# A change to a kernel

A Trainium2 kernel in Tile for eight cores. Each change is traced through the code before it is run; then its result is given, and at the end why.

## The inputs

From the reference program:

~~~python
D_MODEL = 2048
BATCH = 1
SEQ = 512
DEPTH = 1
CHUNK = 64
N_META = 16
FRONT_PAD = CHUNK - N_META
Q_BLOCK = 128
EPS = 1e-6
RET_WIDTH = D_MODEL // 2
RET_DV = 128
RET_HEADS = RET_WIDTH // RET_DV
RET_DK = 128
RET_QK = RET_HEADS * RET_DK
DIFF_WIDTH = D_MODEL // 2
DIFF_DH = 64
DIFF_DV = 2 * DIFF_DH
DIFF_HEADS = DIFF_WIDTH // DIFF_DV
DIFF_QK = DIFF_HEADS * 2 * DIFF_DH
MIX_WIDTH = RET_WIDTH + DIFF_WIDTH
IN_SIZES = [RET_QK, RET_QK, RET_WIDTH, RET_WIDTH, DIFF_QK, DIFF_QK, DIFF_WIDTH, DIFF_WIDTH]
IN_WIDTH = sum(IN_SIZES)
kernel_name = 'hymba_retention_diffattn_chunk_causal'
_drawn_inputs = setup_float32
def setup_float32(seed: int = 0) -> dict:
    key = jax.random.key(0)
    ks = jax.random.split(key, 13)
    f32 = jnp.float32
    return {
        'x': jax.random.normal(ks[0], (BATCH, SEQ, D_MODEL), f32),
        'meta_tokens': jax.random.normal(ks[1], (N_META, D_MODEL), f32),
        'norm_g': 1.0 + 0.01 * jax.random.normal(ks[2], (DEPTH, D_MODEL), f32),
        'w_in': jax.random.normal(ks[3], (DEPTH, D_MODEL, IN_WIDTH), f32) * D_MODEL ** -0.5,
        'w_out': jax.random.normal(ks[4], (DEPTH, MIX_WIDTH, D_MODEL), f32) * MIX_WIDTH ** -0.5,
        'ret_norm_g': 1.0 + 0.01 * jax.random.normal(ks[5], (DEPTH, RET_WIDTH), f32),
        'diff_norm_g': 1.0 + 0.01 * jax.random.normal(ks[6], (DEPTH, DIFF_WIDTH), f32),
        'lambda_q1': 0.1 * jax.random.normal(ks[7], (DEPTH, DIFF_DH), f32),
        'lambda_k1': 0.1 * jax.random.normal(ks[8], (DEPTH, DIFF_DH), f32),
        'lambda_q2': 0.1 * jax.random.normal(ks[9], (DEPTH, DIFF_DH), f32),
        'lambda_k2': 0.1 * jax.random.normal(ks[10], (DEPTH, DIFF_DH), f32),
        'final_norm_g': 1.0 + 0.01 * jax.random.normal(ks[11], (D_MODEL,), f32),
    }
def setup_float32(seed=0):
    import zlib
    import numpy as np
    out = dict(_drawn_inputs(seed))
    spreads = {}
    factors = {'norm_g': 5.747,
     'ret_norm_g': 55.812,
     'diff_norm_g': 64.0,
     'lambda_q1': 26.864,
     'lambda_k1': 41.952,
     'lambda_q2': 28.925,
     'lambda_k2': 43.862,
     'final_norm_g': 33.7}
    for name, (base, spread) in spreads.items():
        noise = np.random.default_rng([zlib.crc32(name.encode()), seed]).standard_normal(out[name].shape)
        drawn = base * np.exp(spread * noise) if base else spread * noise
        out[name] = __import__('jax').numpy.asarray(drawn.astype(out[name].dtype))
    for name, factor in factors.items():
        out[name] = (out[name] * factor).astype(out[name].dtype)
    return out
def setup_inputs():
    return {k: jnp.asarray(v).astype(jnp.bfloat16) for k, v in setup_float32(0).items()}
~~~

## The kernel

This version passes the check below.

~~~python
import numpy as np
import ml_dtypes
import concourse.bass as bass
from concourse import mybir
from concourse.libnrt import PhysicalAddress, logical_to_physical_core_id
from concourse.replica_groups import get_dma_mask_from_physical
BF = mybir.dt.bfloat16
U16 = mybir.dt.uint16
F32 = mybir.dt.float32
ACT = mybir.ActivationFunctionType
ALU = mybir.AluOpType
AX = mybir.AxisListType
D = 2048
KT = 16
NM = 16
PIECES = ((0, 2), (2, 4), (4, 8), (8, 12), (12, 14), (14, 16))
EPS = 1e-6
LAM_INIT = 0.8 - 0.6 * float(np.exp(-0.3 * 0))
NEG = -1e30
OCLIP = 2.0**66
OVER = 2.0**108
FSC = 2.0**-22
LMAX = 88.7
LAMCLIP = 2.0**115
def input_shard_spec():
    return {
        "x": (None, ("core_a", "core_b", "hbm"), None),
        "w_out": (None, None, ("core_a", "core_b", "hbm")),
        "ret_norm_g": (None, ("core_a", "core_b", "hbm")),
        "diff_norm_g": (None, ("core_a", "core_b", "hbm")),
        "final_norm_g": (("core_a", "core_b", "hbm"),),
    }
def _tables():
    bf = ml_dtypes.bfloat16
    p = np.arange(128)
    tab = np.zeros((8, 128, 1152), np.float32)
    lin = np.zeros((8, 2, 528), np.float32)
    pos = 48 + np.arange(528)
    for h in range(8):
        s8 = 2.0 ** (2 - h)
        t, s = p[:, None], p[None, :]
        c = np.where(s > t, -2.0 * s8 * (s - t), 0.0)
        c = np.where((t < 64) & (s >= 64), NEG, c)
        tab[h, :, :128] = c
        lg = np.log(np.float32(1.0 - 2.0 ** (-5.0 - h)))
        s, tt = p[:, None], np.arange(512)[None, :]
        dec = np.exp(lg * np.abs(tt - s)) * 128.0**-0.5
        dec = np.where((s >= 64) & (tt < 64), 0.0, dec)
        tab[h, :, 128:640] = dec
        tab[h, :NM, 640:] = np.exp(lg * ((64 + np.arange(512))[None, :] - (48 + np.arange(NM))[:, None])) * 128.0**-0.5
        lin[h, 0] = s8 * 64 * (pos // 64)
        lin[h, 1] = s8 * (pos % 64)
    return tab.astype(bf), lin.astype(bf)
def kernel(tc, ins, outs):
    nc = tc.nc
    out = outs[0]
    x, w_in, w_out = ins["x"], ins["w_in"], ins["w_out"]
    tab_np, lin_np = _tables()
    tab_d = nc.inline_tensor(tab_np, name="tab_const")
    lin_d = nc.inline_tensor(lin_np, name="lin_const")
    def after(inst, other, why):
        tc.add_manual_dep(inst.ins, other.ins.name, mybir.DependencyInfo(mybir.DependencyClass.Sync, mybir.DependencyReason.DATA), reason=why)
    with (
        tc.sbuf_pool(name="const", bufs=1) as cp,
        tc.sbuf_pool(name="work", bufs=3) as wk,
        tc.psum_pool(name="ptr", bufs=2) as ptr,
        tc.psum_pool(name="ppp", bufs=3) as ppp,
        tc.psum_pool(name="pat", bufs=3) as pat,
        tc.manual_schedule(),
    ):
        def psT(shape, nm, dt=BF):
            return ptr.tile(shape, dt, name=nm, tag="tr")
        def psP(shape, nm):
            return ppp.tile(shape, F32, name=nm, tag="pp")
        def psA(shape, nm):
            return pat.tile(shape, F32, name=nm, tag="at")
        xl = cp.tile([80, D], BF, name="xl")
        gv = cp.tile([16, 128], BF, name="gv")
        hgain = cp.tile([128, 2], BF, name="hgain")
        ws = {g: cp.tile([128, KT, 128], BF, name=f"w_{g}") for g in ("rq", "rk", "dq", "dk")}
        wv = cp.tile([128, KT, 256], BF, name="wv")
        wg = cp.tile([128, KT, 256], BF, name="wg")
        wo = cp.tile([128, KT, 256], BF, name="wo")
        tab = cp.tile([128, 1024], BF, name="tab")
        tabc = cp.tile([128, 128], BF, name="tabc")
        xa = cp.tile([64, 8, 256], BF, name="xa")
        xs = cp.tile([128, 4, 256], BF, name="xs")
        gfin = cp.tile([128, 256], BF, name="gfin")
        lqk = cp.tile([1, 4, 64], BF, name="lqk")
        qd0 = cp.tile([128, 512], BF, name="qd0")
        qd1 = cp.tile([128, 512], BF, name="qd1")
        kd0 = cp.tile([128, 528], BF, name="kd0")
        kd1 = cp.tile([128, 528], BF, name="kd1")
        xq = [cp.tile([128, k1 - k0, 528], BF, name=f"xq{q}") for q, (k0, k1) in enumerate(PIECES)]
        mineq = [cp.tile([128, k1 - k0, 64], BF, name=f"mineq{q}") for q, (k0, k1) in enumerate(PIECES)]
        rbc = cp.tile([128, 528], F32, name="rbc")
        rcol = cp.tile([128, 5], F32, name="rcol")
        rs2 = cp.tile([128, 1], F32, name="rs2")
        twin = cp.tile([64, 2, 64], F32, name="twin")
        dup = cp.tile([128, 64], BF, name="dup")
        rc8 = cp.tile([128, 8], F32, name="rc8")
        scl = cp.tile([128, 8, 2], F32, name="scl")
        rhl = cp.tile([128, 8], BF, name="rhl")
        dhl = cp.tile([128, 8, 64], BF, name="dhl")
        oneb = cp.tile([128, 128], BF, name="oneb")
        ev = [cp.tile([128, 8, 2, 128], BF, name=f"ev{i}") for i in range(4)]
        mine = [cp.tile([128, 2, 128], BF, name=f"mine{i}") for i in range(4)]
        fin = [cp.tile([128, 8, 260 if i == 3 else 258], U16, name=f"fin{i}") for i in range(4)]
        def wload(dst, sec, k0=0, k1=KT):
            src = w_in[0, k0 * 128:k1 * 128, bass.ds(pid * 128 + sec * 1024, 128)].rearrange("(k p) c -> p k c", p=128)
            return nc.sync.dma_start(out=dst, in_=src)
        nc.scalar.dma_start(out=xl[0:64, :], in_=x[0, :, :])
        nc.scalar.dma_start(out=gv[0:16, :], in_=ins["norm_g"][0, :].rearrange("(k p) -> k p", p=128))
        nc.scalar.dma_start(out=xl[64:80, :], in_=ins["meta_tokens"][:, :])
        idf = cp.tile([128, 128], F32, name="idf")
        idb = cp.tile([128, 128], BF, name="idb")
        onesf = cp.tile([128, 128], F32, name="onesf")
        mhalf = cp.tile([128, 2], F32, name="mhalf")
        vmT = cp.tile([128, 2, 128], BF, name="vmT")
        nc.gpsimd.memset(idf[:], 0.0)
        nc.gpsimd.affine_select(out=idf[:], in_=idf[:], compare_op=ALU.not_equal, fill=1.0, base=0, pattern=[[-1, 128]], channel_multiplier=1)
        groups = [list(range(8))]
        with tc.collective(replica_groups=groups, shared_outs=[t[:] for t in xq + ev + fin + [xa, rc8]], sems=16) as cc:
            here = pid = nc.partition_id()
            wload(ws["dq"][:, 0:8, :], 4, 0, 8)
            wload(ws["dk"][:, 0:4, :], 5, 0, 4)
            for j, nm in enumerate(("lambda_q1", "lambda_k1", "lambda_q2", "lambda_k2")):
                nc.sync.dma_start(out=lqk[:, j, :], in_=ins[nm][:, :])
            nc.scalar.preload_act_table(ACT.Exp)
            nc.vector.tensor_copy(out=idb[:], in_=idf[:])
            nc.vector.memset(mhalf[:], -0.5)
            nc.vector.memset(onesf[:], 1.0)
            nc.vector.memset(oneb[:], 1.0)
            nc.vector.tensor_copy(out=twin[:], in_=idf[0:64, 0:64].unsqueeze(1).to_broadcast([64, 2, 64]))
            nc.vector.tensor_tensor(out=dup[:], in0=idb[:, 0:64], in1=idb[:, 64:128], op=ALU.add)
            nc.vector.memset(kd1[0:64, :], 0.0)
            gT = cp.tile([128, 18], F32, name="gT")
            ssq = cp.tile([80, 1], F32, name="ssq")
            rs = cp.tile([80, 1], F32, name="rs")
            junk = cp.tile([80, D], BF, name="junk")
            nlam = cp.tile([128, 1], F32, name="nlam")
            dgx = cp.tile([80, 17], F32, name="dgx")
            acc = [psP([128, 512], "pj") for _ in range(3)] + [psA([128, 512], "pj")]
            def warm(n):
                for _ in range(n):
                    nc.tensor.matmul(acc[0][:, 0:128], lhsT=idb[:], rhs=idb[:], start=True, stop=True)
            warm(16)
            pg = psT([128, 16], "pg")
            nc.tensor.transpose(pg[:], gv[0:16, :], idb[0:16, 0:16])
            nc.vector.tensor_copy(out=gT[:, 0:16], in_=pg[:])
            nc.scalar.activation(out=junk[:], in_=xl[:], func=ACT.Square, accum_out=ssq[:])
            nc.vector.memset(dgx[:], 0.0)
            evq = []
            for q, (k0, k1) in enumerate(PIECES):
                n = k1 - k0
                if k0 % 4 == 0:
                    warm(6 * (k0 == 8))
                    pt = psT([128, 4, 64], "pt")
                    for k in range(k0, k0 + 4):
                        nc.tensor.transpose(pt[:, k - k0, :], xl[0:64, k * 128:(k + 1) * 128], idb[0:64, 0:64])
                o = k0 % 4
                gb = gT[:, k0:k1].unsqueeze(2).to_broadcast([128, n, 64])
                evq.append(nc.vector.tensor_tensor(out=mineq[q][:], in0=pt[:, o:o + n, :], in1=gb, op=ALU.mult))
            def send_x(q):
                inc = cc.remote_dma_broadcast_einops(xq[q][:, :, 16:528], mineq[q][:], remote_sem=cc.sems[q], repeat="R p k t -> S p k (R t)")
                cc.wait_inc(cc.sems[q], inc, acquire=[xq[q][:, :, 16:528]])
            for q in range(3):
                send_x(q)
            nc.vector.memset(qd1[0:64, :], 0.0)
            nc.vector.memset(qd1[0:2, :], 1.0)
            nc.gpsimd.tensor_scalar(out=rs[:], in0=ssq[:], scalar1=1.0 / D, scalar2=EPS, op0=ALU.mult, op1=ALU.add)
            nc.gpsimd.tensor_tensor(out=rs[:], in0=rs[:], in1=mhalf[0:80, 0:1], op=ALU.pow)
            diag = nc.vector.tensor_scalar(out=dgx[64:80, 0:16], in0=idf[64:80, 64:80], scalar1=rs[64:80, :], scalar2=None, op0=ALU.mult)
            nc.gpsimd.memset(rcol[:], 1.0)
            def meta():
                ptm = psT([128, 16, 16], "ptm")
                for k in range(KT):
                    nc.tensor.transpose(ptm[:, k, :], xl[64:80, k * 128:(k + 1) * 128], idb[64:80, 64:80])
                send_stats()
                send_x(3)
                for q, (k0, k1) in enumerate(PIECES):
                    gm = gT[:, k0:k1].unsqueeze(2).to_broadcast([128, k1 - k0, 16])
                    done = nc.vector.tensor_tensor(out=xq[q][:, :, 0:16], in0=ptm[:, k0:k1, :], in1=gm, op=ALU.mult)
                return done
            def lam():
                lneg = dgx[0:1, 16:17]
                lexp = cp.tile([1, 2], F32, name="lexp")
                lsum = cp.tile([1, 2], F32, name="lsum")
                ljunk = cp.tile([1, 64], F32, name="ljunk")
                for j in range(2):
                    nc.vector.scalar_tensor_tensor(out=ljunk[:], in0=lqk[:, 2 * j, :], scalar=1.0, in1=lqk[:, 2 * j + 1, :], op0=ALU.mult, op1=ALU.mult, accum_out=lsum[:, j:j + 1])
                nc.vector.tensor_scalar_min(out=lsum[:], in0=lsum[:], scalar1=LMAX)
                nc.scalar.activation(out=lexp[:], in_=lsum[:], func=ACT.Exp)
                nc.vector.scalar_tensor_tensor(out=lneg, in0=lexp[:, 1:2], scalar=-LAM_INIT, in1=lexp[:, 0:1], op0=ALU.add, op1=ALU.subtract)
                nc.vector.tensor_scalar(out=lneg, in0=lneg, scalar1=LAMCLIP, scalar2=-LAMCLIP, op0=ALU.min, op1=ALU.max)
            def spread():
                pr = psA([128, 17], "pr")
                nc.tensor.matmul(pr[:], lhsT=onesf[0:80, :], rhs=dgx[:], start=True, stop=True)
                done = nc.vector.tensor_copy(out=rbc[:, 0:16], in_=pr[:, 0:16])
                nc.vector.tensor_copy(out=nlam[:], in_=pr[:, 16:17])
                return done
            def send_stats():
                pr = psA([128, 1], "prs")
                nc.tensor.matmul(pr[:], lhsT=twin[:].rearrange("p a b -> p (a b)"), rhs=rs[0:64, :], start=True, stop=True)
                nc.vector.tensor_copy(out=rs2[:], in_=pr[:])
                inc = cc.remote_dma_broadcast_einops(rc8[:], rs2[:], remote_sem=cc.sems[6], repeat="R p o -> S p (R o)")
                cc.wait_inc(cc.sems[6], inc, acquire=[rc8[:]])
            def spread_x():
                nc.vector.tensor_copy(out=rhl[:], in_=rc8[:])
                nc.vector.tensor_tensor(out=rhl[64:128, :], in0=rc8[64:128, :], in1=rhl[64:128, :], op=ALU.subtract)
                nc.vector.tensor_tensor(out=dhl[:], in0=dup[:].unsqueeze(1).to_broadcast([128, 8, 64]), in1=rhl[:].unsqueeze(2).to_broadcast([128, 8, 64]), op=ALU.mult)
                pr = psA([128, 512], "prx")
                nc.tensor.matmul(pr[:], lhsT=oneb[:], rhs=dhl[:].rearrange("p r t -> p (r t)"), start=True, stop=True)
                nc.scalar.copy(out=rbc[:, 16:528], in_=pr[:])
                nc.vector.memset(qd0[64:128, :], 1.0)
                nc.vector.memset(scl[:], FSC * FSC)
            after(wload(ws["dk"][:, 4:8, :], 5, 4, 8), evq[2], "between the x quarters")
            wload(ws["dq"][:, 8:12, :], 4, 8, 12)
            rqT = cp.tile([128, 512], BF, name="rqT")
            rkT = cp.tile([128, 528], BF, name="rkT")
            def xcol(k, a, n):
                q = next(q for q, (k0, k1) in enumerate(PIECES) if k < k1)
                return xq[q][:, k - PIECES[q][0], a:a + n]
            QSPAN = ((16, 256), (272, 256))
            KSPAN = ((0, 272), (272, 256))
            def proj_T(ps, w, span, k0, k1):
                a, n = span
                for k in range(k0, k1):
                    mm = nc.tensor.matmul(ps[:, 0:n], lhsT=w[:, k, :], rhs=xcol(k, a, n), start=k == 0, stop=k == KT - 1)
                return mm
            def evac(dst, ps, p0, p1, span, c0):
                a, n = span
                nc.vector.tensor_tensor(out=dst[p0:p1, c0:c0 + n], in0=ps[p0:p1, 0:n], in1=rbc[p0:p1, a:a + n], op=ALU.mult)
            def evac2(dsts, ps, span, c0):
                a, n = span
                raw = cp.tile([128, n], F32, name=f"raw{c0}")
                nc.scalar.copy(out=raw[:], in_=ps[:, 0:n])
                for p0, dst in zip((0, 64), dsts):
                    nc.gpsimd.tensor_tensor(out=dst[p0:p0 + 64, c0:c0 + n], in0=raw[p0:p0 + 64, :], in1=rbc[p0:p0 + 64, a:a + n], op=ALU.mult)
            plan = [("dq", QSPAN[0]), ("dk", KSPAN[0]), ("dk", KSPAN[1]), ("dq", QSPAN[1])]
            for q, (k0, k1) in enumerate(PIECES):
                for p, m in {0: ((0, 0), (0, 3)), 1: ((1, 0), (1, 3), (0, 1), (0, 2), (1, 1), (1, 2))}.get(q, [(q, m) for m in (0, 3, 1, 2)]):
                    k0, k1 = PIECES[p]
                    if q == 3 and m == 1:
                        spread_x()
                    if q == 2 and m == 1:
                        sent = spread()
                        after(nc.gpsimd.memset(vmT[:], 0.0), sent, "behind the x exchange")
                        send_x(4)
                        after(wload(ws["dk"][:, 12:14, :], 5, 12, 14), sent, "behind the x exchange")
                        wload(ws["dq"][:, 14:16, :], 4, 14, 16)
                        wload(ws["dk"][:, 14:16, :], 5, 14, 16)
                    mm = proj_T(acc[m], ws[plan[m][0]], plan[m][1], k0, k1)
                    if q == 3 and m == 0:
                        after(nc.gpsimd.memset(vmT[:, :, 16:17], 0.0), mm, "behind the weights")
                        send_x(5)
                    if q == 3 and m == 3:
                        last = mm
                if q == 0:
                    cols = meta()
                    lam()
                    after(wload(ws["dk"][:, 8:12, :], 5, 8, 12), cols, "between the x quarters")
                    wload(ws["dq"][:, 12:14, :], 4, 12, 14)
                    nc.sync.dma_start(out=kd0[64:66, :], in_=lin_d[bass.ds(pid, 1), :, :].rearrange("o p f -> (o p) f"))
                    nc.sync.dma_start(out=kd1[0:2, :], in_=lin_d[bass.ds(pid, 1), :, :].rearrange("o p f -> (o p) f"))
            after(wload(ws["rk"][:, 0:2, :], 1, 0, 2), last, "behind the x exchange")
            wload(ws["rk"][:, 2:4, :], 1, 2, 4)
            wload(ws["rk"][:, 4:8, :], 1, 4, 8)
            nc.sync.dma_start(out=tabc[:], in_=tab_d[bass.ds(pid, 1), :, 0:128].rearrange("o p f -> (o p) f"))
            wload(ws["rk"][:, 8:12, :], 1, 8, 12)
            wload(ws["rk"][:, 12:16, :], 1, 12, 16)
            for k in (0, 8):
                wload(ws["rq"][:, k:k + 8, :], 0, k, k + 8)
            for k in (0, 8):
                wload(wv[:, k:k + 8, 0:128], 2, k, k + 8)
                wload(wv[:, k:k + 8, 128:256], 6, k, k + 8)
            nc.sync.dma_start(out=tab[:], in_=tab_d[bass.ds(pid, 1), :, 128:1152].rearrange("o p f -> (o p) f"))
            nc.sync.dma_start(out=hgain[:, 0:1], in_=ins["ret_norm_g"][0, :].rearrange("(p o) -> p o", o=1))
            nc.sync.dma_start(out=hgain[:, 1:2], in_=ins["diff_norm_g"][0, :].rearrange("(p o) -> p o", o=1))
            for h in range(2):
                nc.sync.dma_start(out=rcol[64 * h:64 * h + 64, 0:4], in_=rc8[0:64, h::2])
            nc.sync.dma_start(out=rcol[0:16, 4:5], in_=rs[64:80, :])
            wload(wg[:, :, 0:128], 3)
            wload(wg[:, :, 128:256], 7)
            nc.sync.dma_start(out=wo[:], in_=w_out[0].rearrange("(k p) c -> p k c", p=128))
            nc.sync.dma_start(out=gfin[:], in_=ins["final_norm_g"].rearrange("(o c) -> o c", o=1).to_broadcast([128, 256]))
            AT = {}
            ST = {}
            def scores(i, comps, pools):
                nk = 16 + 128 * (i + 1)
                pieces = [(0, nk)] if nk <= 512 else [(0, 272), (272, nk)]
                if 0 in comps:
                    ST[i] = (wk.tile([128, 2, 2], F32, name="l", tag="l", bufs=4), {}, len(pieces))
                l, P, npc = ST[i]
                ps, mx, bias = {}, {}, {}
                for c in comps:
                    q, k, kp = (qd0, kd0, 66) if c == 0 else (qd1, kd1, 128)
                    for j, (a, b) in enumerate(pieces):
                        ps[c, j] = pools.pop(0)([128, 512], "sc")
                        nc.tensor.matmul(ps[c, j][:, 0:b - a], lhsT=q[0:kp, 128 * i:128 * i + 128], rhs=k[0:kp, a:b], start=True, stop=True)
                for c in comps:
                    a, b = pieces[-1]
                    diag = ps[c, npc - 1][:, b - a - 128:b - a]
                    nc.vector.tensor_tensor(out=diag, in0=diag, in1=tabc[:], op=ALU.add)
                for c in comps:
                    mx[c] = wk.tile([128, 2], F32, name="mx", tag="mx", bufs=4)
                    for j, (a, b) in enumerate(pieces):
                        nc.vector.tensor_reduce(out=mx[c][:, j:j + 1], in_=ps[c, j][:, 0:b - a], axis=AX.X, op=ALU.max)
                for c in comps:
                    bias[c] = wk.tile([128, 1], F32, name="bias", tag="bias", bufs=4)
                    if npc == 2:
                        nc.vector.tensor_scalar(out=bias[c][:], in0=mx[c][:, 0:1], scalar1=mx[c][:, 1:2], scalar2=-0.125, op0=ALU.max, op1=ALU.mult)
                    else:
                        nc.vector.tensor_scalar(out=bias[c][:], in0=mx[c][:, 0:1], scalar1=-0.125, scalar2=None, op0=ALU.mult)
                for c in comps:
                    P[c] = wk.tile([128, 528], BF, name=f"P{c}", tag=f"P{c}", bufs=3)
                    for j, (a, b) in enumerate(pieces):
                        nc.scalar.activation(out=P[c][:, a:b], in_=ps[c, j][:, 0:b - a], func=ACT.Exp, scale=0.125, bias=bias[c][:], accum_out=l[:, c, j:j + 1])
            CW = {}
            def weights(i):
                l, P, npc = ST[i]
                nk = 16 + 128 * (i + 1)
                r = wk.tile([128, 2], F32, name="r", tag="r", bufs=4)
                if npc == 2:
                    nc.vector.tensor_tensor(out=r[:], in0=l[:, :, 0], in1=l[:, :, 1], op=ALU.add)
                    nc.vector.reciprocal(out=r[:], in_=r[:])
                else:
                    nc.vector.reciprocal(out=r[:], in_=l[:, :, 0])
                t1 = wk.tile([128, 528], F32, name="t1", tag="t1", bufs=2)
                t0 = wk.tile([128, 528], F32, name="t0", tag="t0", bufs=2)
                cw = wk.tile([128, 528], BF, name="cw", tag="cw", bufs=3)
                nc.gpsimd.tensor_scalar(out=t1[:, 0:nk], in0=P[1][:, 0:nk], scalar1=r[:, 1:2], scalar2=nlam[:], op0=ALU.mult, op1=ALU.mult)
                nc.gpsimd.tensor_scalar(out=t0[:, 0:nk], in0=P[0][:, 0:nk], scalar1=r[:, 0:1], scalar2=None, op0=ALU.mult)
                nc.gpsimd.tensor_tensor(out=cw[:, 0:nk], in0=t0[:, 0:nk], in1=t1[:, 0:nk], op=ALU.add)
                CW[i] = cw
            def combine(i):
                at = cp.tile([128, 128 * (i + 2)], BF, name=f"at{i}")
                blocks = [0] + [16 + 128 * j for j in range(i + 1)]
                pt = psT([128, 128 * (i + 2)], "pat")
                for m, a in enumerate(blocks):
                    nc.tensor.transpose(pt[:, 128 * m:128 * m + 128], CW[i][:, a:a + 128], idb[:])
                nc.scalar.copy(out=at[:], in_=pt[:])
                AT[i] = at
            pk = [psT([128, 512], "pk", F32) for _ in range(2)]
            proj_T(pk[0], ws["rk"], KSPAN[0], 0, 4)
            proj_T(pk[1], ws["rk"], KSPAN[1], 0, 4)
            evac(qd0, acc[0], 0, 64, QSPAN[0], 0)
            evac(kd0, acc[1], 0, 64, KSPAN[0], 0)
            evac(qd1, acc[0], 64, 128, QSPAN[0], 0)
            evac(kd1, acc[1], 64, 128, KSPAN[0], 0)
            evac2((qd0, qd1), acc[3], QSPAN[1], 256)
            evac2((kd0, kd1), acc[2], KSPAN[1], 272)
            scores(0, (0, 1), [psA, psA])
            proj_T(pk[0], ws["rk"], KSPAN[0], 4, 8)
            proj_T(pk[1], ws["rk"], KSPAN[1], 4, 8)
            scores(1, (0, 1), [psP, psP])
            proj_T(pk[0], ws["rk"], KSPAN[0], 8, 16)
            nc.scalar.copy(out=rkT[:, 0:272], in_=pk[0][:, 0:272])
            weights(0)
            scores(2, (0, 1), [psA, psA])
            proj_T(pk[1], ws["rk"], KSPAN[1], 8, 16)
            weights(1)
            nc.scalar.copy(out=rkT[:, 272:528], in_=pk[1][:, 0:256])
            pq = [psP([128, 512], "pq")]
            proj_T(pq[0], ws["rq"], QSPAN[0], 0, 8)
            scores(3, (0,), [psA, psP])
            weights(2)
            combine(0)
            proj_T(pq[0], ws["rq"], QSPAN[0], 8, 16)
            scores(3, (1,), [psA, psA])
            evac(rqT, pq[0], 0, 128, QSPAN[0], 0)
            pq.append(psP([128, 512], "pq"))
            proj_T(pq[1], ws["rq"], QSPAN[1], 0, 8)
            weights(3)
            combine(1)
            proj_T(pq[1], ws["rq"], QSPAN[1], 8, 16)
            evac(rqT, pq[1], 0, 128, QSPAN[1], 256)
            V = {}
            vm = cp.tile([128, 256], BF, name="vm")
            AR = {}
            PV = {}
            arm = cp.tile([128, 512], BF, name="arm")
            def values(i, k0=0, k1=KT):
                if k0 == 0:
                    PV[i] = psP([128, 512], "pv")
                for k in range(k0, k1):
                    nc.tensor.matmul(PV[i][:, 0:256], lhsT=xcol(k, 16 + 128 * i, 128), rhs=wv[:, k, :], start=k == 0, stop=k == KT - 1)
                if k1 == KT:
                    v = cp.tile([128, 256], BF, name=f"v{i}")
                    nc.scalar.activation(out=v[:], in_=PV[i][:, 0:256], func=ACT.Copy, scale=rcol[:, i:i + 1])
                    V[i] = v
            def ret_scores(j):
                n = 512 - 128 * j
                ps = psA([128, 512], "rsc")
                nc.tensor.matmul(ps[:, 0:n], lhsT=rkT[:, 16 + 128 * j:144 + 128 * j], rhs=rqT[:, 128 * j:512], start=True, stop=True)
                ar = cp.tile([128, n], BF, name=f"ar{j}")
                nc.vector.scalar_tensor_tensor(out=ar[:], in0=ps[:, 0:n], scalar=rcol[:, j:j + 1], in1=tab[:, 0:n], op0=ALU.mult, op1=ALU.mult)
                AR[j] = ar
            values(0, 0, 8)
            ret_scores(0)
            values(0, 8, 16)
            combine(2)
            ret_scores(1)
            psm = psP([128, 2, 16], "pvm")
            for h in range(2):
                for k in range(KT):
                    nc.tensor.matmul(psm[:, h, :], lhsT=wv[:, k, 128 * h:128 * h + 128], rhs=xcol(k, 0, 16), start=k == 0, stop=k == KT - 1)
            nc.vector.tensor_tensor(out=vmT[:, :, 0:16], in0=psm[:], in1=rbc[:, 0:16].unsqueeze(1).to_broadcast([128, 2, 16]), op=ALU.mult)
            ps = psA([128, 512], "rscm")
            nc.tensor.matmul(ps[:], lhsT=rkT[:, 0:128], rhs=rqT[:], start=True, stop=True)
            nc.vector.scalar_tensor_tensor(out=arm[:], in0=ps[:], scalar=rcol[:, 4:5], in1=tab[:, 512:1024], op0=ALU.mult, op1=ALU.mult)
            nc.vector.tensor_scalar(out=gT[:, 16:17], in0=hgain[:, 0:1], scalar1=0.5, scalar2=None, op0=ALU.mult)
            nc.vector.tensor_scalar(out=gT[:, 17:18], in0=hgain[:, 1:2], scalar1=0.5 * (1.0 - LAM_INIT), scalar2=None, op0=ALU.mult)
            values(1, 0, 8)
            pt = psT([128, 2, 128], "pvt")
            for h in range(2):
                nc.tensor.transpose(pt[:, h, :], vmT[:, h, :], idb[:])
            nc.scalar.copy(out=vm[:], in_=pt[:].rearrange("p h e -> p (h e)"))
            ret_scores(2)
            ret_scores(3)
            values(1, 8, 16)
            onT = [cp.tile([128, 2, 128], BF, name=f"onT{i}") for i in range(4)]
            ON = {}
            def attend(i):
                at = AT[i]
                po = psA([128, 256], "po")
                nc.tensor.matmul(po[:, 128:256], lhsT=at[:, 0:128], rhs=vm[:, 128:256], start=True, stop=False)
                for j in range(i + 1):
                    nc.tensor.matmul(po[:, 128:256], lhsT=at[:, 128 * (j + 1):128 * (j + 2)], rhs=V[j][:, 128:256], start=False, stop=j == i)
                nc.tensor.matmul(po[:, 0:128], lhsT=arm[:, 128 * i:128 * i + 128], rhs=vm[:, 0:128], start=True, stop=False)
                for j in range(i + 1):
                    nc.tensor.matmul(po[:, 0:128], lhsT=AR[j][:, 128 * (i - j):128 * (i - j) + 128], rhs=V[j][:, 0:128], start=False, stop=j == i)
                st = wk.tile([128, 6], F32, name="st", tag="st", bufs=4)
                mv = wk.tile([128, 3], F32, name="mv", tag="mv", bufs=4)
                sc = wk.tile([128, 2], F32, name="sc2", tag="sc2", bufs=4)
                jk = wk.tile([128, 128], F32, name="jk", tag="jk", bufs=2)
                dss = wk.tile([128, 1], F32, name="dss", tag="dss", bufs=4)
                od = wk.tile([128, 128], F32, name="od", tag="od", bufs=2)
                on = wk.tile([128, 256], BF, name="on", tag="on", bufs=2)
                nc.vector.tensor_scalar(out=od[:], in0=po[:, 128:256], scalar1=OCLIP, scalar2=-OCLIP, op0=ALU.min, op1=ALU.max)
                nc.scalar.activation(out=jk[:], in_=od[:], func=ACT.Square, scale=2.0**-10, accum_out=dss[:])
                nc.vector.bn_stats(out=st[:], in_=po[:, 0:128])
                nc.vector.bn_aggr(out=mv[:, 0:2], in_=st[:])
                nc.vector.tensor_scalar(out=mv[:, 2:3], in0=dss[:], scalar1=OVER, scalar2=2.0**13, op0=ALU.min, op1=ALU.mult)
                nc.vector.tensor_scalar(out=sc[:], in0=mv[:, 1:3], scalar1=EPS, scalar2=None, op0=ALU.add)
                nc.gpsimd.tensor_tensor(out=sc[:], in0=sc[:], in1=mhalf[:], op=ALU.pow)
                nc.vector.scalar_tensor_tensor(out=sc[:, 1:2], in0=dss[:], scalar=OVER, in1=sc[:, 1:2], op0=ALU.is_lt, op1=ALU.mult)
                nc.vector.tensor_scalar(out=on[:, 128:256], in0=od[:], scalar1=sc[:, 1:2], scalar2=None, op0=ALU.mult)
                nc.vector.tensor_scalar(out=on[:, 0:128], in0=po[:, 0:128], scalar1=mv[:, 0:1], scalar2=sc[:, 0:1], op0=ALU.subtract, op1=ALU.mult)
                ON[i] = on
            def turn(i):
                pt = psT([128, 2, 128], "pon")
                for h in range(2):
                    nc.tensor.transpose(pt[:, h, :], ON[i][:, 128 * h:128 * h + 128], idb[:])
                for h in range(2):
                    nc.scalar.activation(out=onT[i][:, h, :], in_=pt[:, h, :], func=ACT.Copy, scale=gT[:, 16 + h:17 + h])
            PG = {}
            def gate_mm(i, h):
                if h == 0:
                    PG[i] = psP([128, 2, 128], "pgate")
                for k in range(KT):
                    nc.tensor.matmul(PG[i][:, h, :], lhsT=wg[:, k, 128 * h:128 * h + 128], rhs=xcol(k, 16 + 128 * i, 128), start=k == 0, stop=k == KT - 1)
            def gate_mix(i):
                a = 16 + 128 * i
                z = wk.tile([128, 2, 128], BF, name="z", tag="z", bufs=2)
                th = wk.tile([128, 2, 128], BF, name="th", tag="th", bufs=2)
                zo = wk.tile([128, 2, 128], BF, name="zo", tag="zo", bufs=2)
                nc.vector.tensor_tensor(out=z[:], in0=PG[i][:], in1=rbc[:, a:a + 128].unsqueeze(1).to_broadcast([128, 2, 128]), op=ALU.mult)
                nc.scalar.activation(out=th[:], in_=z[:], func=ACT.Tanh, scale=0.5)
                nc.vector.tensor_tensor(out=zo[:], in0=z[:], in1=onT[i][:], op=ALU.mult)
                nc.vector.scalar_tensor_tensor(out=mine[i][:], in0=th[:], scalar=1.0, in1=zo[:], op0=ALU.add, op1=ALU.mult)
                inc = cc.remote_dma_broadcast_einops(ev[i][:].rearrange("p r h t -> p r (h t)"), mine[i][:].rearrange("p h t -> p (h t)"), remote_sem=cc.sems[7 + i], repeat="R p f -> S p R f")
                cc.wait_inc(cc.sems[7 + i], inc, acquire=[ev[i][:]])
            PY = {}
            COLS = (((0, 256),), ((0, 192), (192, 64)))
            def outproj(i, h=0):
                c0, w = COLS[i == 3][h]
                py = psP([128, 256], "py")
                if i == 3:
                    nc.tensor.matmul(py[:, 0:w], lhsT=idb[:], rhs=xs[:, i, c0:c0 + w], start=True, stop=False)
                for k in range(KT):
                    nc.tensor.matmul(py[:, 0:w], lhsT=ev[i][:, k % 8, k // 8, :], rhs=wo[:, k, c0:c0 + w], start=i < 3 and k == 0, stop=k == KT - 1)
                y = py
                if i < 3:
                    y = wk.tile([128, 256], F32, name="y", tag="y", bufs=2)
                    nc.vector.tensor_tensor(out=y[:], in0=py[:, 0:256], in1=xs[:, i, :], op=ALU.add)
                PY[i, h] = y
                if i == 3 and h == 0:
                    gain(i)
                if h == 0:
                    hj = wk.tile([128, 256], BF, name="hj", tag="hj", bufs=2)
                    nc.scalar.activation(out=hj[:, 0:w], in_=y[:, 0:w], func=ACT.Square, scale=D**-0.5, accum_out=fin[i][:, 0, 256:258].bitcast(F32))
            def gain(i, h=0):
                c0, w = COLS[i == 3][h]
                y = PY[i, h]
                if h == 1:
                    yc = wk.tile([128, 64], F32, name="yc", tag="yc", bufs=1)
                    hj = wk.tile([128, 64], F32, name="hk", tag="hk", bufs=1)
                    nc.vector.tensor_copy(out=yc[:], in_=y[:, 0:w])
                nc.vector.tensor_tensor(out=fin[i][:, 0, c0:c0 + w].bitcast(BF), in0=y[:, 0:w], in1=gfin[:, c0:c0 + w], op=ALU.mult)
                if h == 1:
                    nc.vector.scalar_tensor_tensor(out=hj[:], in0=yc[:], scalar=1.0 / D, in1=yc[:], op0=ALU.mult, op1=ALU.mult, accum_out=fin[i][:, 0, 258:260].bitcast(F32))
            def gather(tiles):
                for arm in tc.SwitchCoreId([mybir.EngineType.Pool], n=128):
                    me = arm.logical % 8
                    if me == 0:
                        continue
                    to = logical_to_physical_core_id(arm.logical - me, 0, trn_type="TRN2")
                    pa = PhysicalAddress.from_phys(to)
                    for i in tiles:
                        cc.remote_dma(fin[i][:, me, :], fin[i][:, 0, :], remote_sem=cc.sems[11 + i], pid=pa.pnc, routing_id=pa.rid, dma_engine_mask=get_dma_mask_from_physical(arm.pa.phys, to))
            FS = {}
            def factor(i):
                cc.wait_inc(cc.sems[11 + i], 80, acquire=[fin[i][:, 1:, :]])
                fs = wk.tile([128, 1], F32, name="fs", tag="fs", bufs=4)
                nh = 2 if i == 3 else 1
                sq = wk.tile([128, 8, nh], F32, name="sq", tag="sq", bufs=2)
                nc.vector.scalar_tensor_tensor(out=sq[:], in0=fin[i][:, :, 256:].bitcast(F32), scalar=EPS / (8 * nh), in1=scl[:, :, 0:nh], op0=ALU.add, op1=ALU.mult, accum_out=fs[:])
                if i == 0:
                    nc.gpsimd.tensor_tensor(out=fs[:], in0=fs[:], in1=mhalf[:, 0:1], op=ALU.pow)
                else:
                    nc.vector.reciprocal(out=fs[:], in_=fs[:])
                    nc.scalar.activation(out=fs[:], in_=fs[:], func=ACT.Sqrt)
                FS[i] = fs
            def store(i, a, b, eng, issue=nc.sync):
                ot = wk.tile([128, 8, 256], BF, name="ot", tag="ot", bufs=10)
                src, dst = fin[i][:, a:b, 0:256].bitcast(BF), ot[:, 0:b - a, :]
                if eng is nc.scalar:
                    nc.scalar.activation(out=dst, in_=src, func=ACT.Copy, scale=FS[i][:])
                else:
                    nc.vector.tensor_scalar(out=dst, in0=src, scalar1=FS[i][:], scalar2=None, op0=ALU.mult)
                rows = out[0, 128 * i:128 * i + 128, :].rearrange("p (r f) -> p r f", r=8)
                issue.dma_start(out=rows[:, a:b, :], in_=dst)
            OT = {}
            attend(0)
            inc = cc.remote_dma_broadcast_einops(xa[:], xl[0:64, :].rearrange("p (s f) -> p s f", s=8), remote_sem=cc.sems[15], rearrange="R p S f -> S p R f")
            cc.wait_inc(cc.sems[15], inc, acquire=[xa[:]])
            for h in range(2):
                nc.sync.dma_start(out=xs[64 * h:64 * h + 64, :, :], in_=xa[:, h::2, :])
            values(2)
            combine(3)
            attend(1)
            values(3)
            turn(0)
            attend(2)
            gate_mm(0, 0)
            turn(1)
            attend(3)
            gate_mm(0, 1)
            gate_mix(0)
            turn(2)
            gate_mm(1, 0)
            gate_mm(1, 1)
            gate_mix(1)
            gate_mm(2, 0)
            turn(3)
            gate_mm(2, 1)
            gate_mix(2)
            gate_mm(3, 0)
            gate_mm(3, 1)
            gate_mix(3)
            nc.vector.tensor_scalar(out=gfin[:], in0=gfin[:], scalar1=FSC, scalar2=None, op0=ALU.mult)
            nc.scalar.preload_act_table(ACT.Sqrt)
            outproj(0)
            gain(0)
            outproj(1)
            gain(1)
            gather((0, 1))
            with tc.If(here == 0):
                factor(0)
            outproj(2)
            with tc.If(here == 0):
                store(0, 0, 8, nc.vector)
            gain(2)
            with tc.If(here == 0):
                factor(1)
                store(1, 0, 4, nc.vector)
                store(1, 4, 8, nc.scalar)
            outproj(3, 0)
            outproj(3, 1)
            gain(3, 1)
            gather((2, 3))
            with tc.If(here == 0):
                factor(2)
                store(2, 0, 4, nc.vector)
                store(2, 4, 8, nc.vector)
                factor(3)
                store(3, 0, 2, nc.vector)
                store(3, 6, 8, nc.scalar, nc.scalar)
                store(3, 2, 6, nc.vector)
~~~

## The check

Each version is built for the chip and then run in the instruction-level simulator with its race detector on. The run must end, and the outputs must be finite and agree with the reference within bounds. A version can fail by a data race, a semaphore race, a deadlock, NaN or inf, wrong values, a read of memory that it has not written, or a refusal by the build. The simulator fills memory that was never written with NaN and refuses most reads of bytes that still belong to an earlier tile. Tile gives a tile its slot at its first write; tiles of one tag take their slots in the order in which the code first writes them, while other ready work may be reordered; a deadlock over slots is found when the kernel is built.

## Change 1, to the kernel above

~~~diff
--- before.py
+++ after.py
@@ -239,7 +239,7 @@
                     nc.gpsimd.tensor_tensor(out=dst[p0:p0 + 64, c0:c0 + n], in0=raw[p0:p0 + 64, :], in1=rbc[p0:p0 + 64, a:a + n], op=ALU.mult)
             plan = [("dq", QSPAN[0]), ("dk", KSPAN[0]), ("dk", KSPAN[1]), ("dq", QSPAN[1])]
             for q, (k0, k1) in enumerate(PIECES):
-                for p, m in {0: ((0, 0), (0, 3)), 1: ((1, 0), (1, 3), (0, 1), (0, 2), (1, 1), (1, 2))}.get(q, [(q, m) for m in (0, 3, 1, 2)]):
+                for p, m in {0: ((0, 0), (0, 3)), 1: ((1, 0), (1, 3), (0, 1), (0, 2), (1, 1), (1, 2))}.get(q, [(q, m) for m in ((0, 3, 1, 2) if q < 5 else (0, 3))]):
                     k0, k1 = PIECES[p]
                     if q == 3 and m == 1:
                         spread_x()
@@ -249,7 +249,7 @@
                         send_x(4)
                         after(wload(ws["dk"][:, 12:14, :], 5, 12, 14), sent, "behind the x exchange")
                         wload(ws["dq"][:, 14:16, :], 4, 14, 16)
-                        wload(ws["dk"][:, 14:16, :], 5, 14, 16)
+                        wload(ws["dk"][:, 14:15, :], 5, 14, 15)
                     mm = proj_T(acc[m], ws[plan[m][0]], plan[m][1], k0, k1)
                     if q == 3 and m == 0:
                         after(nc.gpsimd.memset(vmT[:, :, 16:17], 0.0), mm, "behind the weights")
@@ -263,7 +263,11 @@
                     wload(ws["dq"][:, 12:14, :], 4, 12, 14)
                     nc.sync.dma_start(out=kd0[64:66, :], in_=lin_d[bass.ds(pid, 1), :, :].rearrange("o p f -> (o p) f"))
                     nc.sync.dma_start(out=kd1[0:2, :], in_=lin_d[bass.ds(pid, 1), :, :].rearrange("o p f -> (o p) f"))
-            after(wload(ws["rk"][:, 0:2, :], 1, 0, 2), last, "behind the x exchange")
+            after(wload(ws["dk"][:, 15:16, :], 5, 15, 16), last, "behind the x exchange")
+            for k in (14, 15):
+                for m in (1, 2):
+                    proj_T(acc[m], ws[plan[m][0]], plan[m][1], k, k + 1)
+            wload(ws["rk"][:, 0:2, :], 1, 0, 2)
             wload(ws["rk"][:, 2:4, :], 1, 2, 4)
             wload(ws["rk"][:, 4:8, :], 1, 4, 8)
             nc.sync.dma_start(out=tabc[:], in_=tab_d[bass.ds(pid, 1), :, 0:128].rearrange("o p f -> (o p) f"))
~~~

### Trace

1. The diff, in order.
 - Hunk 1: the piece loop at q = 5 visits m = 0, 3 instead of 0, 3, 1, 2. It touches `acc[1]` and `acc[2]`, slabs 14 and 15.
 - Hunk 2: the load of `ws["dk"]` slabs 14:16 inside q = 2, m = 1 shrinks to slab 14.
 - Hunk 3: slab 15 is loaded after the loop with the edge on `last`; four `proj_T` calls are added for k = 14, 15 and m = 1, 2; the `rk` 0:2 load loses its own `after`.
 No pool tag, new tile or collective semaphore appears.

2. Is every slab still multiplied once, for each of the four accumulators? `PIECES` ends (8,12), (12,14), (14,16).
 - For m = 1: q = 1 runs (0,2) and (2,4); q = 2 gives 4..7; q = 3 gives 8..11; q = 4 gives 12, 13 with the full tuple, since 4 < 5. The added loop gives 14 and 15. m = 2 is the same.
 - For m = 0 and 3: q = 5 still gives 14 and 15.
 Sixteen slabs for each, none twice.

3. Flags. `start=k == 0, stop=k == KT - 1` sits in `proj_T`, with its own `k`. The call with (14, 15) issues one matmul without start or stop; (15, 16) issues one with stop. `acc[1]` and `acc[2]` are opened by p = 0 in q = 1 and closed at k = 15. Does alternating m = 1, 2, 1, 2 disturb an open group? Each [128, 512] fp32 tile fills 2 KiB, one bank, and the Trainium skill's PSUM page says a first matmul clears bits only in its own bank and written quadrants. `acc[1]` and `acc[2]` occupy separate banks, and no start matmul is issued into either after k = 0. The sums keep their k order, so the values are the same.

4. Which weights do these matmuls use? `plan[1]` is ("dk", (0, 272)) and `plan[2]` is ("dk", (272, 256)). `xcol` with k = 14, 15 skips to q = 5, index 0 or 1 of `xq[5]`. Columns 0:16 come from `meta()`, 16:528 from `send_x(5)`, whose `wait_inc` with `acquire` is traced at q = 3. The q = 5 matmuls of m = 0 and 3 already read the same tile, so the moved ones come later than an ordered reader.

5. Are the dk bytes written before being read? The bytes by slab: 0:4, 4:8, 8:12, 12:14 by lines left alone; 14:15 by `wload(ws["dk"][:, 14:15, :], 5, 14, 15)` at q = 2; 15:16 by the new line. Both loads are traced before the added loop, so Tile records a read-after-write on each and makes the tensor queue wait. No slab-14 or slab-15 reader of dk remains earlier: q = 5 reads only dq 14:16.

6. Shapes. With k0 = 15, the source is rows 1920:2048, rearranged to [128, 1, 128], and the destination slice is [128, 1, 128]. Rows end exactly at 2048. Runs are 256 bytes, one per partition: 128 descriptors, far below the per-engine limit. A plain bf16 copy is legal on the sync queue.

7. Could the moved load make a cycle? `last` is set at q = 3, m = 3, a dq matmul over slabs 8..11. It needs dq 8:12 and `xq[3]`, all issued before. The slab-15 DMA waits on that matmul; the k = 15 matmuls wait on the DMA. `last` stands ahead of the k = 15 matmuls in the tensor queue and depends on none of them, so the edges run one way. Sync queue items ahead of it wait on `evq[2]`, `cols` or `sent`, all earlier as well.

8. What did the `rk` 0:2 load lose? Its edge only delayed it; it writes `ws["rk"]`, which nobody touched before, and its reader `proj_T(pk[0], ...)` comes later with a tracked dependence. It now stands behind the slab-15 load on the sync queue, and correctness does not need that order.

9. Neighbours on the tensor queue. The added four matmuls come before `pk` and the `evac` lines. `evac(kd0, acc[1], ...)` and `evac2(..., acc[2], ...)` are traced after them, so their reads follow the stop matmuls. Slots for `scores` and `pq` still free after those evacuations. Names: the loop rebinds `m` and `k`; later uses rebind them again or hold local ones, and `last` and `mm` are not rebound.

10. Forecast. The riskiest new access is the k = 15 matmul reading `ws["dk"][:, 15, :]`, delivered late. It is closed by the `wload` traced before it and the tracked dependence. The rest is a reorder with the same sums, so the version is expected to pass.

Verdict before the run: it passes the check (chance of passing: 95 in 100).

### Result

The version passed the check.

## Why change 1 passed

A near version read memory that it had not written, or went out of bounds:

~~~text
concourse.bass_interp.WorkerFailure: Worker process crashed during simulation: 2 (exit code 1), 4 (exit code 1), 5 (exit code 1), 6 (exit code 1), 7 (exit code 1), 8 (exit code 1)
Worker 2 raised RuntimeError: Attempt to read data for sbuf tensor w_dk_117 (id: 12) accessed memory that's uninitialized
(The other workers' errors are in this exception's `raised`, and on stderr.)
~~~

From that version to this one:

~~~diff
--- before.py
+++ after.py
@@ -264,8 +264,8 @@
                     nc.sync.dma_start(out=kd0[64:66, :], in_=lin_d[bass.ds(pid, 1), :, :].rearrange("o p f -> (o p) f"))
                     nc.sync.dma_start(out=kd1[0:2, :], in_=lin_d[bass.ds(pid, 1), :, :].rearrange("o p f -> (o p) f"))
+            after(wload(ws["dk"][:, 15:16, :], 5, 15, 16), last, "behind the x exchange")
             for k in (14, 15):
                 for m in (1, 2):
                     proj_T(acc[m], ws[plan[m][0]], plan[m][1], k, k + 1)
-            after(wload(ws["dk"][:, 15:16, :], 5, 15, 16), last, "behind the x exchange")
             wload(ws["rk"][:, 0:2, :], 1, 0, 2)
             wload(ws["rk"][:, 2:4, :], 1, 2, 4)
~~~

The place most easily broken is slab 15 of `ws["dk"]`. The change cuts the load at q = 2 to `ws["dk"][:, 14:15, :]`, so only one line now fills slab 15: `after(wload(ws["dk"][:, 15:16, :], 5, 15, 16), last, "behind the x exchange")`. Its two readers are the added `proj_T` calls with k = 15, m = 1 and 2. In the passing version the load is written above that loop. Tile tracks read-after-write from the accesses already traced, so the matmuls get a wait on the DMA.

The near version differs only in having the same load below the loop. There the k = 15 matmuls had no earlier writer to wait for. Its message, "Attempt to read data for sbuf tensor w_dk_117 (id: 12) accessed memory that's uninitialized", names the dk weight tile, and slab 15 is the only slab whose writer follows its reader in the code; the message does not name the instruction, but the k = 15 matmuls are the only readers of slab 15, and moving that one load above them removed the fault. The rule comes from Tile's dependency tracking in code order, and the message agrees with it.

The sums stay complete: m = 1 and 2 skip q = 5, and the loop over k = 14, 15 supplies those two slabs once each, with stop on k = 15.

The trace in hindsight. Step 5 decided it: both loads "are traced before the added loop", so the tensor queue waits for slab 15. Step 10 named the same read as the riskiest. Step 7 also holds: `last` is the q = 3, m = 3 matmul, ahead of the k = 15 matmuls, so the edge closes no cycle. The near run bears out the concern of step 5; the pass settles the cycle question of step 7 and the flags of step 3 for the simulator. Chip not run.

To carry over. When a weight load is split and part of it is moved beside new readers in a Tile kernel, check for each slab that its load stands above its first reader in the code, since a read is made to wait only for a write already traced.
